# A change to a kernel

A Trainium2 kernel in Tile. Each change is traced through the code before it is run; then its result is given, and at the end why.

## The inputs

From the reference program:

~~~python
D_MODEL = 1024
BATCH = 1
SEQ = 2048
DEPTH = 1
DEC_BATCH = 8
DEC_SEQ = 8
PAST_LEN = 8192
PAGE_SIZE = 128
D_MIX = D_MODEL
D_A = D_MIX // 2
N_GROUPS_A = 4
GROUP_A = D_A // N_GROUPS_A
CHUNK = 128
D_B = D_MIX - D_A
N_HEADS_B = 8
HEAD_DIM = D_B // N_HEADS_B
PATTERNS = ((128, 1), (512, 4), (2048, 16))
WINDOW_MAX = 2048
BLK = 128
D_PLE = 256
EPS = 1e-6
NEG = -1e30
SCALE = HEAD_DIM ** -0.5
SPLITS = [D_A, 2 * D_A, 3 * D_A, 3 * D_A + D_B, 3 * D_A + 2 * D_B, 3 * D_A + 3 * D_B]
D_IN = 3 * D_A + 4 * D_B
kernel_name = "hymba_gmlp_dilated_attn_step"
_drawn_inputs = setup_inputs
def setup_inputs(seed: int = 0) -> dict:
    key = jax.random.key(seed)
    ks = jax.random.split(key, 24)
    wb = min(WINDOW_MAX, PAST_LEN)
    f = jnp.float32
    def nrm(k, shape, scale=1.0):
        return jax.random.normal(k, shape, f) * scale
    def gain(k, shape):
        return 1.0 + 0.02 * jax.random.normal(k, shape, f)
    return {
        "x_prompt": nrm(ks[0], (BATCH, SEQ, D_MODEL)),
        "x_sample": nrm(ks[1], (DEC_BATCH, DEC_SEQ, D_MODEL)),
        "cache_k": nrm(ks[2], (DEPTH, DEC_BATCH, wb, N_HEADS_B, HEAD_DIM)),
        "cache_v": nrm(ks[3], (DEPTH, DEC_BATCH, wb, N_HEADS_B, HEAD_DIM)),
        "p_prompt": nrm(ks[4], (DEPTH, BATCH, SEQ, D_PLE)),
        "p_sample": nrm(ks[5], (DEPTH, DEC_BATCH, DEC_SEQ, D_PLE)),
        "g_norm": gain(ks[6], (DEPTH, D_MODEL)),
        "w_in": nrm(ks[7], (DEPTH, D_MODEL, D_IN), D_MODEL ** -0.5),
        "w_s": nrm(ks[8], (DEPTH, N_GROUPS_A, CHUNK, CHUNK), CHUNK ** -0.5),
        "b_s": 1.0 + 0.02 * nrm(ks[9], (DEPTH, N_GROUPS_A, CHUNK)),
        "g_va": gain(ks[10], (DEPTH, N_GROUPS_A, GROUP_A)),
        "g_oa": gain(ks[11], (DEPTH, N_GROUPS_A, GROUP_A)),
        "g_q": gain(ks[12], (DEPTH, HEAD_DIM)),
        "g_k": gain(ks[13], (DEPTH, HEAD_DIM)),
        "g_ob": gain(ks[14], (DEPTH, N_HEADS_B, HEAD_DIM)),
        "w_out": nrm(ks[15], (DEPTH, D_MIX, D_MODEL), D_MIX ** -0.5),
        "w_ple": nrm(ks[16], (DEPTH, D_PLE, D_MODEL), D_PLE ** -0.5),
        "g_ple": gain(ks[17], (DEPTH, D_MODEL)),
        "w_ple_gate": nrm(ks[18], (DEPTH, D_MODEL, D_MODEL), D_MODEL ** -0.5),
    }
def setup_inputs(seed=0):
    import zlib
    import numpy as np
    out = dict(_drawn_inputs(seed))
    spreads = {}
    factors = {'g_norm': 2.709,
     'b_s': 64.0,
     'g_va': 7.29,
     'g_oa': 29.821,
     'g_q': 8.0,
     'g_k': 2.807,
     'g_ob': 32.973,
     'g_ple': 53.552}
    for name, (base, spread) in spreads.items():
        noise = np.random.default_rng([zlib.crc32(name.encode()), seed]).standard_normal(out[name].shape)
        drawn = base * np.exp(spread * noise) if base else spread * noise
        out[name] = __import__('jax').numpy.asarray(drawn.astype(out[name].dtype))
    for name, factor in factors.items():
        out[name] = (out[name] * factor).astype(out[name].dtype)
    return out
~~~

## The kernel

This version passes the check below. Parts that the changes do not touch are left out, as marked.

~~~python
import heapq
import itertools
import math
from contextlib import ExitStack, nullcontext
import concourse.bass as bass
import concourse.tile as tile
from concourse import bass_utils, mybir
from concourse.masks import make_identity
from concourse._compat import with_exitstack
F16 = mybir.dt.float16
F32 = mybir.dt.float32
BF16 = mybir.dt.bfloat16
I32 = mybir.dt.int32
# ... lines 14 to 18 left out
P = 128
D = 1024
T = 2048
NT = T // P
TS = 64
NB = 8
NH = 8
HD = 64
KT = D // P
EPS = 1e-6
# ... lines 29 to 32 left out
XS = 2.0 ** 10
VS = 2.0 ** -15
MAGIC = float(0x5F3759DF)
# ... lines 36 to 43 left out
P_LAG = 5500.0
T_LAG = 5500.0
# ... lines 46 to 49 left out
class Pump:
    def __init__(self, depth, lag, lag2):
        self.depth, self.lag, self.lag2 = depth, lag, lag2
        self.now = 0.0
        self.n = 0
        self.due = []
        self.units = []
        self.made = []
# ... lines 58 to 60 left out
        self.credit = 0.0
        self.rate = 0.8
        self.stretch = 1.0
    def later(self, dt, fn):
        heapq.heappush(self.due, (self.now + dt, self.n, fn))
        self.n += 1
    def unit(self, start, first, mid, second):
        self.units.append((start, first, mid, second))
    def _due(self):
        while self.due and self.due[0][0] <= self.now:
            heapq.heappop(self.due)[2]()
    def _step(self):
        while self.made and self.made[0][0] <= self.now and len(self.pend) < self.depth:
            _, mid, second = self.made.pop(0)
            mid()
            self.pend.append((self.now + self.lag2, second))
        if self.pend and self.pend[0][0] <= self.now:
            cost = self.pend.pop(0)[1]()
        elif self.units and len(self.made) < self.depth and self.units[0][0] <= self.now:
            _, first, mid, second = self.units.pop(0)
            cost = first()
            self.made.append((self.now + cost + self.lag, mid, second))
        elif self.units or self.made or self.pend or not self.back or self.ready > self.now:
            return None
        else:
            try:
                cost, wait = next(self.back[0])
                self.ready = self.now + cost + wait * self.stretch
            except StopIteration:
                self.back.pop(0)
                cost = 0.0
        self.now += cost
        self._due()
        return cost
    def tick(self, ns):
        self.now += ns
# ... lines 97 to 103 left out
    def run(self, until):
        while not until():
            if self._step() is None:
                t = [q[0][0] for q in (self.due, self.pend) if q]
                if self.made and len(self.pend) < self.depth:
                    t.append(self.made[0][0])
                if self.units and len(self.made) < self.depth:
                    t.append(self.units[0][0])
                if self.back and not (self.units or self.made or self.pend):
                    t.append(self.ready)
                self.now = max(self.now, min(t))
                self._due()
@with_exitstack
# ... lines 117 to 122 left out
):
# ... lines 124 to 143 left out
    cst = ctx.enter_context(tc.tile_pool(name="cst", bufs=1))
    sml = ctx.enter_context(tc.tile_pool(name="sml", bufs=4))
    drm = ctx.enter_context(tc.tile_pool(name="drm", bufs=1, space=DRAM))
    pump = Pump(3, P_LAG, T_LAG)
    uid = [0]
    def nm(s):
        uid[0] += 1
# ... lines 151 to 174 stand in the diff
        return y
    def bcast_load(t, src_ap, n, off=0):
# ... lines 177 to 185 stand in the diff
                            fill=NEG, base=0, channel_multiplier=-1)
    nc.gpsimd.affine_select(mask[:, 1, :], mask[:, 1, :], pattern=[[-1, P]], compare_op=ALU.is_ge,
                            fill=NEG, base=0, channel_multiplier=1)
    gno = cst.tile([P, KT], F32, name="gno")
    nc.sync.dma_start(gno, bass.AP(tensor=g_norm.tensor, offset=g_norm.offset, ap=[[1, P], [P, KT]]),
                      allow_slow_non_contiguous=True)
    gn2 = cst.tile([P, KT], F32, name="gn2")
    nc.vector.tensor_tensor(gn2, gno, gno, op=ALU.mult)
    gkS = cst.tile([P, HD], F32, name="gkS")
    gqS = cst.tile([P, HD], F32, name="gqS")
    bsT = cst.tile([P, 4], F32, name="bsT")
    nc.gpsimd.dma_start(bsT, bass.AP(tensor=b_s.tensor, offset=b_s.offset, ap=[[1, P], [P, 4]]),
                      allow_slow_non_contiguous=True)
    bsS = cst.tile([P, 4], F32, name="bsS")
    wsT = cst.tile([P, 4, 2, P], F16, name="wsT")
    cS = cst.tile([P, 1], F32, name="cS")
    bd8 = cst.tile([TS, 4, TS], F32, name="bd8")
    gqk = cst.tile([P, HD], F32, name="gqk")
# ... lines 204 to 212 left out
    qd = drm.tile([TS, 512], F32, name="qd")
    kd = drm.tile([TS, 512], F32, name="kd")
    vd = drm.tile([TS, 512], F32, name="vd")
    gzd = drm.tile([TS, 512], F32, name="gzd")
    q4 = ctx.enter_context(tc.tile_pool(name="q4", bufs=25))
    def q4t(shape, dt, name):
        return q4.tile(shape, dt, name=nm(name), tag="q4")
    wk = ctx.enter_context(tc.tile_pool(name="wk", bufs=2))
    ps = ctx.enter_context(tc.tile_pool(name="ps", bufs=2, space=PSUM))
    def pst(tag, bufs, name=None):
        return ps.tile([P, 512], F32, name=nm("ps" + tag), tag=tag, bufs=bufs)
# ... lines 224 to 230 stand in the diff
        bcast_load(gqB, g_q, HD)
        gkB = wk.tile([P, HD], F32, name="gkB", tag="sq", bufs=2)
        bcast_load(gkB, g_k, HD)
        nc.vector.tensor_scalar(gkS, gkB, 2.0 ** -12, None, op0=ALU.mult)
        nc.vector.tensor_scalar(gqS, gqB, SCALE * 2.0 ** -12, None, op0=ALU.mult)
        gg = wk.tile([P, HD], F32, name="gg", tag="th", bufs=2)
        nc.vector.tensor_tensor(gg, gqB, gkB, op=ALU.mult)
        s2 = small(1, "s2s")
        g2 = wk.tile([P, HD], F32, name="g2", tag="th", bufs=2)
        nc.vector.scalar_tensor_tensor(g2, gg, 1.0, gg, op0=ALU.mult, op1=ALU.mult, accum_out=s2)
        nc.vector.tensor_scalar(s2, s2, 1e-30, None, op0=ALU.max)
        y2 = rsqrt(s2, 1)
        nc.vector.tensor_scalar(gqk, gg, y2, None, op0=ALU.mult)
        nc.vector.tensor_scalar(psc, s2, y2, SCALE * 2.0 ** -24, op0=ALU.mult, op1=ALU.mult)
        nc.vector.tensor_scalar(nsc, psc, -1.0, None, op0=ALU.mult)
    def prep_consts():
# ... lines 247 to 251 left out
        col = small(1)
# ... lines 253 to 260 left out
        pt = pst("t", 1)
# ... lines 262 to 285 left out
    def wprep(kind, i, fast=False, room=None):
        c0, ns = (1536, 4) if kind == "B" else (0, 3)
        ncol = P * ns
        st = []
        for kp in range(4):
            t = room[:, kp] if room is not None else q4t([P, 2, 512], F32, "wst")
            for k2 in range(2):
                r0 = (2 * kp + k2) * P
                src = win[r0:r0 + P, c0:c0 + 512 * ns].rearrange("p (s c) -> p s c", c=512)[:, :, P * i:P * i + P]
# ... lines 295 to 300 left out
        ss = small(KT, "wss", 2)
# ... lines 302 to 314 left out
        col = small(1)
        wlast["sum"] = nc.vector.tensor_reduce(col, ss, axis=AX.X, op=ALU.add)
        yield 0.0
        sg = allsum(col)
        y = scales(sg, -10.0)
        gS = small(KT, "gS", 2)
        nc.vector.tensor_scalar(gS, gno, y[:, 0:1], None, op0=ALU.mult)
        sc = small(8, "wsc", 3)
        nc.vector.tensor_copy(sc[:, 0:2], y)
# ... lines 324 to 329 stand in the diff
            w = q4t([P, 2, 2, 512], F16, "wt")
            for k2 in range(2):
                kt = 2 * kp + k2
                src = st[kp][:, k2, :ncol]
                wlast["hi"] = nc.scalar.activation(w[:, k2, 0, :ncol], src, AF.Copy, scale=gS[:, kt:kt + 1])
                wlast["lo"] = nc.vector.scalar_tensor_tensor(w[:, k2, 1, :ncol], src, gS[:, kt:kt + 1],
                                                             w[:, k2, 0, :ncol], op0=ALU.mult, op1=ALU.subtract)
            wt.append(w)
            yield 0.0
        chunks[kind, i] = (wt, sc, ncol)
# ... lines 340 to 342 left out
    def xload(j):
        m = P if j < NT else TS
        if j < NX:
            xst.append(room[:, 4 + j] if j < 2 else q4t([P, D], F32, "xst"))
        nc.sync.dma_start(xst[j % NX][:m], xp[j * P:j * P + m] if j < NT else xsm)
    def xnorm(j, *behind_):
        m = P if j < NT else TS
        xt = xst[j % NX]
        hl = q4t([P, 2, D], F16, "xhl")
# ... lines 352 to 359 stand in the diff
        xt = xst[j % NX]
        hl, y = xhl[j]
        with after(*behind_):
            nc.scalar.activation(hl[:m, 0], xt[:m], AF.Copy, scale=y)
            nc.vector.scalar_tensor_tensor(hl[:m, 1], xt[:m], y, hl[:m, 0], op0=ALU.mult, op1=ALU.subtract)
        xhl[j] = hl
    def xtrans(j):
        m = P if j < NT else TS
        hl = xhl.pop(j)
# ... lines 369 to 390 left out
    def fold(g, n, tag, bufs=2):
        c = wk.tile([P, 512], F32, name=nm("fold"), tag=tag, bufs=bufs)
        nc.scalar.activation(c[TS:, :n], g[TS:, :n], AF.Copy)
        nc.sync.dma_start(c[:TS, :n], c[TS:, :n])
        def end():
            nc.vector.tensor_tensor(c[:TS, :n], c[:TS, :n], g[:TS, :n], op=ALU.add)
            return c
        return end
    kq = {}
# ... lines 400 to 406 stand in the diff
        v_open.append(0)
        raw = wk.tile([P, 4, 256], F32, name=nm("raw"), tag="raw", bufs=2)
        v16 = wk.tile([P, 4, 258], F16, name=nm("v16"), tag="v16", bufs=3)
        vo = wk.tile([P, 4, P], F32, name=nm("vo"), tag="tmpA", bufs=2)
        gz = wk.tile([P, 4, P], F32, name=nm("gz"), tag="gz", bufs=2)
        vv = v16.rearrange("p j (h c) -> p j h c", h=2)
        nc.vector.memset(vv[:, :, :, 64:65], 1.0)
        return dict(raw=raw, ss=ss, v16=v16, vv=vv, vo=vo, gz=gz, n=njt, m=m, jg=jg, hp=hp)
    def b_evac(G, q, g, sc):
# ... lines 416 to 418 left out
        sq = wk.tile([P, 256], F32, name=nm("sq"), tag="sq", bufs=2)
        nc.scalar.activation(sq[:m], g[:m, 0:256], AF.Square)
        nc.vector.tensor_reduce(G["ss"][:m, q * 4:(q + 1) * 4], sq[:m].rearrange("p (a d) -> p a d", d=HD),
                                axis=AX.X, op=ALU.add)
        if m == P:
            gv = g[:, 256:384].rearrange("p (h d) -> p h d", h=2)
            vh = G["vv"][:, q, :, 0:64]
            nc.scalar.activation(vh, gv, AF.Copy, scale=VS)
            nc.vector.scalar_tensor_tensor(G["vv"][:, q, :, 65:129], gv, VS, vh, op0=ALU.mult, op1=ALU.subtract)
        nc.scalar.activation(G["vo"][:m, q, :], g[:m, 256:384], AF.Copy, scale=sc[:m, 1:2])
        th = wk.tile([P, P], F32, name=nm("th"), tag="th", bufs=2)
        nc.scalar.activation(th[:m], g[:m, 384:512], AF.Tanh, scale=sc[:m, 2:3])
        nc.vector.scalar_tensor_tensor(G["gz"][:m, q, :], th[:m], 1.0, g[:m, 384:512], op0=ALU.add, op1=ALU.mult)
    def b_norm(G, sc, gch):
# ... lines 433 to 455 stand in the diff
            nc.sync.dma_start(rows(kwin, c0, P), ko)
            nc.sync.dma_start(rows(vwin, c0, P), G["vo"])
            nc.sync.dma_start(rows(vscr[hp], 0, 258), G["v16"])
            nc.sync.dma_start(rows(zscr[hp], 0, P), G["gz"])
        else:
            gs = G["gz"][:m, 0, :]
            nc.vector.tensor_scalar(gs, gs, sc[:m, 2:3], None, op0=ALU.mult)
            qo, ko, vo = G["raw"][:m, 0, 0:128], G["raw"][:m, 0, 128:256], G["vo"][:m, 0, :]
            nc.sync.dma_start(knew[:, c0:c0 + P], ko)
            nc.sync.dma_start(kd[:, c0:c0 + P], ko)
# ... lines 466 to 468 left out
            nc.sync.dma_start(gzd[:, c0:c0 + P], gs)
    def b_trans(G):
        jg = G["jg"]
        qk2 = kq[G["hp"]]
# ... lines 473 to 488 stand in the diff
    def a_group(g, jg, njt, m):
        ss = small(4, "ass", 2)
        if m == P:
# ... lines 492 to 498 stand in the diff
    def a_evac(G, q, g, sc):
        m = G["m"]
        nc.scalar.activation(G["ua"][:m, q, :], g[:m, 0:256], AF.Copy)
        nc.scalar.activation(G["gz"][:m, q, :], g[:m, 128:256], AF.Square, accum_out=G["ss"][:m, q:q + 1])
        th = wk.tile([P, P], F32, name=nm("th"), tag="th", bufs=2)
        nc.scalar.activation(th[:m], g[:m, 256:384], AF.Tanh, scale=sc[:m, 2:3])
        nc.vector.scalar_tensor_tensor(G["gz"][:m, q, :], th[:m], 1.0, g[:m, 256:384], op0=ALU.add, op1=ALU.mult)
    def a_norm(G, sc, gch):
# ... lines 507 to 518 stand in the diff
            v3 = vhl.rearrange("p a (j c) -> p a j c", c=P)
            nc.scalar.activation(v3[:, 0], va, AF.Copy)
            nc.vector.tensor_tensor(v3[:, 1], va, v3[:, 0], op=ALU.subtract)
            G["vh"], G["vl"] = vh, vl
        else:
            vn = wk.tile([P, P], F32, name=nm("vn"), tag="th", bufs=2)
            nc.vector.tensor_tensor(vn[:m], va[:, 0, :], gch[:m, 1, :], op=ALU.mult)
            nc.sync.dma_start(vanew[:, c0:c0 + P], vn[:m])
    def a_mix(G, sc, gch):
# ... lines 528 to 530 left out
        if m == P:
            with behind():
# ... lines 533 to 546 stand in the diff
            nc.scalar.activation(G["u"][:m, q, :], t[:, q, :], AF.Square, accum_out=s2[:m, q:q + 1])
        ms = small(4, "ams", 2)
# ... lines 549 to 556 stand in the diff
            nc.sync.dma_start(cats[:, c0:c0 + P], t[:, 0, :])
    def vload(hp, pat, grp):
        t = wk.tile([P, 4, 258], F16, name=nm("vt"), tag="v", bufs=3)
        if pat == 2:
            src = vscr[hp][grp * 512:(grp + 1) * 512].rearrange("(p j) c -> p j c", j=4)
        else:
            src = vscr[hp].rearrange("(p g j) c -> g p j c", g=4, j=4)[grp]
        nc.sync.dma_start(t, src)
        vt[hp, pat, grp] = t
    vt = {}
# ... lines 567 to 601 stand in the diff
                nc.sync.dma_start(o["pT"][:, :2 * o["n"] // P, :], o["pc"][:, :2 * o["n"]], transpose=True)
            def second(pat=pat, g=g, sub=sub, o=o):
                with behind():
                    cost = stage_c(hp, pat, g, sub, o["r"], o["pT"])
                if pat == 1 and (sub[0][0] == 0 and g or sub[0][0] == 3 and g == 3):
                    v_open.pop(0)
                if grp is None and sub[0][0] == 2 and g == 3:
                    pump.later(R_LAG, lambda: comb(0))
                return cost
            pump.unit(start, first, mid, second)
        def comb(jg):
            got = comb_load(hp, jg)
            def work():
                combine(hp, jg, sc, *got)
                if jg < 3:
                    pump.later(R_LAG, lambda: comb(jg + 1))
# ... lines 618 to 624 stand in the diff
        sm = wk.tile([P, 512], F32, name=nm("sm"), tag="sm", bufs=2)
        smv = sm[:, :ns * 2 * kw]
        sm4 = smv.rearrange("p (s h k) -> p s h k", s=ns, h=2)
# ... lines 628 to 635 stand in the diff
                i = 2 * s + h
                nc.vector.tensor_tensor_reduce(sm4[:, s, h], pss[:, s, h], mk, 1.0, -3.0e38,
                                               op0=ALU.add, op1=ALU.max, accum_out=mx[:, i:i + 1])
        sl = sub[0][0]
        nb = r[:, sl:sl + ns, :, HD + 1]
        nc.vector.tensor_scalar(nb, mx[:, :2 * ns].rearrange("p (s h) -> p s h", h=2), nsc, LNP,
                                op0=ALU.mult, op1=ALU.add)
        for s in range(ns):
            for h in range(2):
                nc.scalar.activation(sm4[:, s, h], sm4[:, s, h], AF.Exp, bias=r[:, sl + s, h, HD + 1:HD + 2], scale=psc)
        n = ns * 2 * kw
        pc = wk.tile([P, 1024], F16, name=nm("pc"), tag="pc", bufs=3)
        nc.vector.tensor_copy(pc[:, :n], smv)
        nc.vector.tensor_tensor(pc[:, n:2 * n], smv, pc[:, :n], op=ALU.subtract)
        return pc, n, 4 * ns * (kw * 0.416 + 8)
# ... lines 651 to 655 left out
        for s, (slot, prev, _, _) in enumerate(sub):
# ... lines 657 to 683 left out
    def comb_load(hp, jg):
        rows = lambda t, w: t[jg * 512:(jg + 1) * 512, 0:w].rearrange("(j p) c -> p j c", p=P)
        rr = []
# ... lines 687 to 690 left out
        gz = wk.tile([P, 4, P], F32, name=nm("gzl"), tag="gzl", bufs=1)
        nc.sync.dma_start(gz, rows(zscr[hp], P))
        return rr, gz
    def combine(hp, jg, sc, rr, gz):
        e = small(24, "e24", 2).rearrange("p (i a) -> p i a", i=3)
        nb = [t[:, :, HD + 1] for t in rr]
        mn = small(8, "mn8", 2)
        nc.vector.tensor_tensor(mn, nb[0], nb[1], op=ALU.min)
        nc.vector.tensor_tensor(mn, mn, nb[2], op=ALU.min)
        for i in range(3):
            nc.vector.tensor_tensor(e[:, i, :], mn, nb[i], op=ALU.subtract)
# ... lines 702 to 715 stand in the diff
        nc.vector.tensor_tensor(dn, rr[0][:, :, 64], rr[0][:, :, 64], op=ALU.mult)
        nc.vector.tensor_scalar(dn, dn, sc[:, 4:5], None, op0=ALU.mult)
# ... lines 718 to 726 stand in the diff
    def wprep3(src, nkt, label):
        nkp = nkt // 2
        ss = small(16, "w3s", 2)
        st = []
        for kp in range(nkp):
            for hf in range(2):
                t = q4t([P, 2, 512], F32, "w3st")
                nc.sync.dma_start(t, src[kp * 256:(kp + 1) * 256, hf * 512:(hf + 1) * 512]
                                  .rearrange("(k p) c -> p k c", p=P))
                st.append(t)
# ... lines 737 to 744 left out
        col = small(1)
# ... lines 746 to 749 left out
        sc = small(4, "w3c", 4)
# ... lines 751 to 770 left out
    def halves_T(t, nk, m, label):
# ... lines 772 to 774 left out
        else:
            hl = wk.tile([P, 2, nk * P], F16, name=nm("hl3"), tag="v16", bufs=3)
# ... lines 777 to 805 left out
    def p3_load(j):
# ... lines 807 to 811 left out
        pt = wk.tile([P, 256], F32, name=nm("p3"), tag="sq", bufs=2)
# ... lines 813 to 828 left out
    def p3_out(j):
        s = S[j]
        m = s["m"]
        o, inv, _ = s.pop("catT")
# ... lines 833 to 836 left out
        for hf in range(2):
            sl = slice(hf * 512, hf * 512 + 512)
# ... lines 839 to 842 left out
    def p3_ple(j):
        s = S[j]
# ... lines 845 to 862 stand in the diff
            nc.vector.scalar_tensor_tensor(e[:m, sl], gs[hf][:m], y, C["gple"][:m, sl], op0=ALU.mult, op1=ALU.mult)
        s["e"] = e
    def p3_gate(j, end=False):
        s = S[j]
        m = s["m"]
        o, inv, _ = s.pop("hT")
        gs = gemm2(o, KT, wg, m, ((0, 0), (1, 0), (0, 1), (1, 1))) if end else gemm2(o, KT, wg, m)
        cm = small(1, "cmg")
        nc.vector.tensor_scalar(cm[:m], inv[:m], sg[:m, 1:2], 0.5, op0=ALU.mult, op1=ALU.mult)
        t = wk.tile([P, D], F32, name=nm("tg"), tag="raw", bufs=2)
# ... lines 873 to 884 left out
        at = [0]
# ... lines 886 to 918 left out
    C = {}
# ... lines 920 to 968 left out
    def sample(hp):
# ... lines 970 to 973 left out
        qs, ks, vs, kT, s3, wn, w3, wnT, o = (C[k] for k in ("qs", "ks", "vs", "kT", "s3", "wn", "w3", "wnT", "o"))
# ... lines 975 to 983 left out
        def load(name, src, tag="v"):
# ... lines 985 to 989 left out
        pt = pst("t", 1)
# ... lines 991 to 1055 left out
        pt = pst("t", 1)
        for c in range(4):
            nc.tensor.transpose(pt[:, c * P:(c + 1) * P], w5[:, c * P:(c + 1) * P], ident)
        for par, wz in ((0, wzE), (1, wzO)):
            src = pt.rearrange("p (c j r x) -> p c j r x", c=4, j=4, r=2)
# ... lines 1061 to 1064 left out
        pt = pst("t", 1)
        nc.tensor.transpose(pt[:96, 0:P], w3, ident)
        nc.tensor.transpose(pt[:TS, P:2 * P], wn, ident)
        for par, wz in ((0, w3E), (1, w3O)):
            src = pt[:96, 0:P].rearrange("p (j r x) -> p j r x", j=4, r=2)
# ... lines 1070 to 1081 left out
        for i, quad in enumerate(quads):
            V = Vs.pop(0)
            V3s.append(load3(i))
            with behind():
                for c in range(4):
                    for b, v in zip(quad, V):
                        q0 = 32 * (b // 2)
# ... lines 1089 to 1098 left out
        for th in range(2):
            acc = pst("o", 2)
            for i, quad in enumerate(quads):
# ... lines 1102 to 1104 left out
                with behind():
                    for b, v in zip(quad, V3):
                        q0 = 32 * (b // 2)
# ... lines 1108 to 1122 left out
        nc.vector.tensor_scalar(den, den, EPS, None, op0=ALU.mult)
# ... lines 1124 to 1130 left out
    def all_samples():
        C.update(carve())
        bcast_load(C["gple"], g_ple, D)
        samp_consts()
        for hp in range(4):
            yield from sample(hp)
# ... lines 1137 to 1149 stand in the diff
    xst = []
    xload(0)
# ... lines 1152 to 1157 left out
    for _ in range(5):
# ... lines 1159 to 1163 left out
    for _ in range(2):
        next(w0)
    xhalves(1, wlast["hi"], wlast["lo"])
    for _ in w0:
        pass
    folded = {}
    for ci, (kind, i) in enumerate(order):
        wt, sc, ncol = chunks[kind, i]
        held = []
# ... lines 1173 to 1176 left out
        pump.rate = 0.6
        pump.stretch = S_0
        gch = gains.pop() if ci else None
        G = None
        for j in range(NT + 1):
# ... lines 1182 to 1201 left out
            if ci == 0 and j == 2:
                gain_load(*order[0])
                gch = gains.pop()
            if j == 6 and ci + 1 < len(order):
                gain_load(*order[ci + 1])
            if j % 4 == 0:
                mk = b_group if kind == "B" else a_group
                G = mk(i, j // 4, 4, P) if j < NT else mk(i, 4, 1, TS)
            g = gemm(j, wt, ncol)
            if ci + 1 < len(order):
                for _ in range(1 if ci else FIRST_PREP[j]):
                    next(nxt, None)
            else:
                for _ in range(LAST_PREP[j]):
                    if next(nxt, None):
                        break
                if j == 14:
                    pump.run(lambda: joined.get(3))
                    ring["cat"].append(q4t([P, D], F32, "cat"))
                    ring["x"].append(q4t([P, D], F32, "x3"))
                    p3_load(0)
                elif j == 15:
                    p3_cat(0)
            if j == NT:
                def end(G=G, f=fold(g, ncol, "tmpA"), sc=sc, gch=gch, kind=kind, i=i):
                    if kind == "B":
                        b_evac(G, 0, f(), sc)
                        b_norm(G, sc, gch)
                        if i == 3:
                            pump.back.append(all_samples())
                    else:
                        a_evac(G, 0, f(), sc)
                        a_norm(G, sc, gch)
                        pump.later(MIX_LAG, lambda: a_mix(G, sc, gch))
                    folded[kind, i] = True
                pump.later(T_LAG, end)
                continue
            if kind == "B":
# ... lines 1240 to 1254 left out
                    kq[i] = wk.tile([P, 6, T], F16, name=nm("qk2"), tag="qk2", bufs=1)
# ... lines 1256 to 1265 left out
    pump.rate = 0.5
    pump.stretch = S_1
# ... lines 1268 to 1270 left out
    for _ in range(2):
# ... lines 1272 to 1302 left out
def kernel(**inputs):
# ... lines 1304 to 1310 left out
    for name in _INS:
        a = _np.ascontiguousarray(inputs[name])
        arrays[f"in_{name}_dram"] = a
        args.append(nc.dram_tensor(f"in_{name}_dram", a.shape, _mybir.dt.from_np(a.dtype), kind="ExternalInput").ap())
    for i, (shape, dtype) in enumerate(_OUTS):
        dt = _mybir.dt.from_np(_np.dtype(dtype))
        args.append(nc.dram_tensor(f"out_{i}_dram", shape, dt, kind="ExternalOutput").ap())
# ... lines 1318 to 1321 left out
~~~

## The check

Each version is built for the chip and then run in the instruction-level simulator with its race detector on. The run must end, and the outputs must be finite and agree with the reference within bounds. A version can fail by a data race, a semaphore race, a deadlock, NaN or inf, wrong values, a read of memory that it has not written, or a refusal by the build. The simulator fills memory that was never written with NaN and refuses most reads of bytes that still belong to an earlier tile. Tile gives a tile its slot at its first write; tiles of one tag take their slots in the order in which the code first writes them, while other ready work may be reordered; a deadlock over slots is found when the kernel is built.

## Change 1, to the kernel above

~~~diff
--- before.py
+++ after.py
@@ -151,24 +151,16 @@
         return f"{s}_{uid[0]}"
     def small(n, tag=None, bufs=4, p=P):
         return sml.tile([P, n], F32, name=nm("sm"), tag=tag or f"s{n}", bufs=bufs)
-    def rsqrt(src, n, p=P, mul=1.0):
+    def rsqrt(src, n, p=P):
         y = small(n, f"rsy{n}")[:p]
-        t = small(n, f"rst{n}", 2)[:p]
-        nc.vector.tensor_scalar(y.bitcast(I32), src.bitcast(I32), -0.5, MAGIC, op0=ALU.mult, op1=ALU.add)
-        nc.vector.tensor_tensor(t, y, y, op=ALU.mult)
-        nc.vector.tensor_tensor(t, t, src, op=ALU.mult)
-        nc.vector.scalar_tensor_tensor(t, t, -10.0 / 3.0, t, op0=ALU.add, op1=ALU.mult)
-        nc.vector.scalar_tensor_tensor(y, t, 5.0, y, op0=ALU.add, op1=ALU.mult)
-        nc.vector.tensor_tensor(t, y, y, op=ALU.mult)
-        nc.vector.scalar_tensor_tensor(t, t, -0.5 * 0.375 ** 3 * mul, src, op0=ALU.mult, op1=ALU.mult)
-        nc.vector.scalar_tensor_tensor(y, t, 1.5 * 0.375 * mul, y, op0=ALU.add, op1=ALU.mult)
+        nc.gpsimd.tensor_tensor(y, src, mhalf[:p, :n], op=ALU.pow)
         return y
     def scales(sg, low):
-        sgs = small(1, "sgs")
+        sgs = small(1, "sgs", 2)
         nc.vector.tensor_scalar(sgs, sg, 1e-30, None, op0=ALU.max)
-        e = small(1, "sge").bitcast(I32)
+        e = small(1, "sge", 2).bitcast(I32)
         nc.vector.tensor_scalar(e, sgs.bitcast(I32), -(2.0 ** -24), MAGIC * 2.0 ** -23, op0=ALU.mult, op1=ALU.add)
-        y = small(2, "sgy")
+        y = small(2, "sgy", 3)
         yi = y.bitcast(I32)
         nc.vector.tensor_scalar(yi[:, 0:1], e, 15.0, 2.0 ** 23, op0=ALU.add, op1=ALU.mult)
         nc.vector.tensor_scalar(yi[:, 1:2], e, 254.0 - 15.0 + low, -(2.0 ** 23), op0=ALU.subtract, op1=ALU.mult)
@@ -177,9 +169,11 @@
         nc.gpsimd.dma_start(t, bass.AP(tensor=src_ap.tensor, offset=src_ap.offset + off, ap=[[0, P], [1, n]]))
     ident = cst.tile([P, P], F32, name="ident")
     make_identity(nc, ident)
-    ones = cst.tile([P, P], F32, name="ones")
+    ones = cst.tile([P, 1], F32, name="ones")
     nc.gpsimd.memset(ones, 1.0)
     nc.scalar.activation(small(1), ones[:, 0:1], AF.Square)
+    mhalf = cst.tile([P, 16], F32, name="mhalf")
+    nc.gpsimd.memset(mhalf, -0.5)
     mask = cst.tile([P, 2, P], BF16, name="mask")
     nc.gpsimd.memset(mask, 0.0)
     nc.gpsimd.affine_select(mask[:, 0, :], mask[:, 0, :], pattern=[[1, P]], compare_op=ALU.is_ge,
@@ -224,7 +218,7 @@
     xT = {}
     def allsum(col):
         pt = pst("o", 2)
-        nc.tensor.matmul(pt[:, 0:1], lhsT=ones, rhs=col, start=True, stop=True)
+        nc.tensor.matmul(pt[:, 0:1], lhsT=ones.to_broadcast([P, P]), rhs=col, start=True, stop=True)
         return pt[:, 0:1]
     def prep_qk():
         gqB = wk.tile([P, HD], F32, name="gqB", tag="sq", bufs=2)
@@ -324,6 +318,7 @@
         nc.vector.tensor_scalar(sc[:, 2:3], sc[:, 1:2], 0.5, None, op0=ALU.mult)
         nc.vector.tensor_scalar(sc[:, 3:4], sc[:, 0:1], sc[:, 0:1], XS * XS * EPS, op0=ALU.mult, op1=ALU.mult)
         nc.vector.tensor_scalar(sc[:, 4:5], sc[:, 3:4], VS * VS, None, op0=ALU.mult)
+        nc.vector.tensor_scalar(sc[:, 5:6], sc[:, 3:4], 2.0 ** -24, None, op0=ALU.mult)
         yield 0.0
         wt = []
         for kp in range(4):
@@ -352,8 +347,8 @@
         s2 = small(1, "xs2")
         with after(*behind_):
             xsq[j] = nc.scalar.activation(hl[:m, 1].bitcast(BF16), xt[:m], AF.Square, accum_out=s2[:m])
-            nc.vector.tensor_scalar(s2[:m], s2[:m], 1.0 / D, EPS, op0=ALU.mult, op1=ALU.add)
-            y = rsqrt(s2[:m], 1, m, XS)
+            nc.vector.tensor_scalar(s2[:m], s2[:m], XS ** -2 / D, XS ** -2 * EPS, op0=ALU.mult, op1=ALU.add)
+            y = rsqrt(s2[:m], 1, m)
         xhl[j] = hl, y
     def xhalves(j, *behind_):
         m = P if j < NT else TS
@@ -400,7 +395,7 @@
     def b_group(hp, jg, njt, m):
         ss = small(16, "bss", 2)
         if m < P:
-            t = wk.tile([P, 512], F32, name=nm("sb"), tag="sb", bufs=1)
+            t = wk.tile([P, 512], F32, name=nm("sb"), tag="gz", bufs=2)
             cut = lambda a, b: t[:, a:b].unsqueeze(1)
             return dict(raw=cut(0, 256), vo=cut(256, 384), gz=cut(384, 512), ss=ss, n=njt, m=m, jg=jg, hp=hp)
         pump.run(lambda: len(v_open) < 3)
@@ -433,23 +428,29 @@
         m, n, hp, jg = G["m"], G["n"], G["hp"], G["jg"]
         c0 = hp * P
         ms = small(16, "bms", 2)
-        nc.vector.tensor_scalar(ms[:m, :4 * n], G["ss"][:m, :4 * n], 1.0 / HD, sc[:m, 3:4], op0=ALU.mult, op1=ALU.add)
-        y = rsqrt(ms[:m, :4 * n], 4 * n, m, 2.0 ** 12)
-        rv = G["raw"][:m, :n, :].rearrange("p j (a d) -> p (j a) d", d=HD)
-        nc.gpsimd.tensor_tensor(rv, rv, y.unsqueeze(2).to_broadcast([m, 4 * n, HD]), op=ALU.mult)
+        nc.vector.tensor_scalar(ms[:m, :4 * n], G["ss"][:m, :4 * n], 2.0 ** -24 / HD, sc[:m, 5:6], op0=ALU.mult, op1=ALU.add)
+        y = rsqrt(ms[:m, :4 * n], 4 * n, m)
+        y4 = y.rearrange("p (j a) -> p j a", a=4)
         kv = G["raw"][:m, :n, 128:256].rearrange("p j (h d) -> p j h d", d=HD)
         qv = G["raw"][:m, :n, 0:128].rearrange("p j (h d) -> p j h d", d=HD)
         if m == P:
             ko = wk.tile([P, 4, P], F32, name=nm("ko"), tag="tmpA", bufs=2)
             for q in range(n):
-                nc.gpsimd.tensor_tensor(ko[:, q, :].rearrange("p (h d) -> p h d", d=HD), kv[:, q],
+                for h in range(2):
+                    nc.vector.scalar_tensor_tensor(qv[:, q, h], qv[:, q, h], y4[:, q, h:h + 1], gqk,
+                                                   op0=ALU.mult, op1=ALU.mult)
+                nc.vector.tensor_tensor(kv[:, q], kv[:, q], y4[:, q, 2:4].unsqueeze(2).to_broadcast([P, 2, HD]),
+                                        op=ALU.mult)
+                nc.vector.tensor_tensor(ko[:, q, :].rearrange("p (h d) -> p h d", d=HD), kv[:, q],
                                         gkS.unsqueeze(1).to_broadcast([P, 2, HD]), op=ALU.mult)
-                nc.gpsimd.tensor_tensor(qv[:, q], qv[:, q], gqk.unsqueeze(1).to_broadcast([P, 2, HD]), op=ALU.mult)
-        else:
-            nc.gpsimd.tensor_tensor(kv[:, 0], kv[:, 0], gkS[:m].unsqueeze(1).to_broadcast([m, 2, HD]), op=ALU.mult)
-            nc.gpsimd.tensor_tensor(qv[:, 0], qv[:, 0], gqS[:m].unsqueeze(1).to_broadcast([m, 2, HD]), op=ALU.mult)
+        else:
+            for h in range(2):
+                nc.vector.scalar_tensor_tensor(qv[:, 0, h], qv[:, 0, h], y4[:, 0, h:h + 1], gqS[:m],
+                                               op0=ALU.mult, op1=ALU.mult)
+                nc.vector.scalar_tensor_tensor(kv[:, 0, h], kv[:, 0, h], y4[:, 0, h + 2:h + 3], gkS[:m],
+                                               op0=ALU.mult, op1=ALU.mult)
         gzv = G["gz"][:m, :n, :]
-        nc.gpsimd.tensor_tensor(gzv, gzv, gch[:m, 0, :].unsqueeze(1).to_broadcast([m, n, P]), op=ALU.mult)
+        nc.vector.tensor_tensor(gzv, gzv, gch[:m, 0, :].unsqueeze(1).to_broadcast([m, n, P]), op=ALU.mult)
         if m == P:
             r0 = jg * 512
             rows = lambda t, a, w: t[r0:r0 + 512, a:a + w].rearrange("(j p) c -> p j c", p=P)
@@ -473,16 +474,16 @@
         raw = G["raw"].rearrange("p j (a h d) -> p j a h d", a=2, h=2)
         for q0 in (0, 2):
             qkc = wk.tile([P, 2, 768], F16, name=nm("qkc"), tag="hl", bufs=2)
-            qv = qkc[:, :, 0:256].rearrange("p j (h c d) -> p j h c d", h=2, c=2)
-            k_h = qkc[:, :, 256:512].rearrange("p j (h c d) -> p j h c d", h=2, c=2)
-            k_l = qkc[:, :, 512:768].rearrange("p j (h c d) -> p j h c d", h=2, c=2)
+            q_h = qkc[:, :, 0:256].rearrange("p j (h c d) -> p j h c d", h=2, c=2)
+            q_l = qkc[:, :, 256:512].rearrange("p j (h c d) -> p j h c d", h=2, c=2)
+            kv = qkc[:, :, 512:768].rearrange("p j (h c d) -> p j h c d", h=2, c=2)
             for q in range(2):
                 qs, ks = raw[:, q0 + q, 0], raw[:, q0 + q, 1]
-                kd_ = ks.unsqueeze(2).to_broadcast([P, 2, 2, HD])
-                nc.scalar.activation(qv[:, q, :, 0, :], qs, AF.Copy)
-                nc.scalar.activation(k_h[:, q], kd_, AF.Copy)
-                nc.vector.tensor_tensor(qv[:, q, :, 1, :], qs, qv[:, q, :, 0, :], op=ALU.subtract)
-                nc.vector.tensor_tensor(k_l[:, q], kd_, k_h[:, q], op=ALU.subtract)
+                qd_ = qs.unsqueeze(2).to_broadcast([P, 2, 2, HD])
+                nc.scalar.activation(kv[:, q, :, 0, :], ks, AF.Copy)
+                nc.scalar.activation(q_h[:, q], qd_, AF.Copy)
+                nc.vector.tensor_tensor(kv[:, q, :, 1, :], ks, kv[:, q, :, 0, :], op=ALU.subtract)
+                nc.vector.tensor_tensor(q_l[:, q], qd_, q_h[:, q], op=ALU.subtract)
             for q in range(2):
                 j = jg * 4 + q0 + q
                 nc.sync.dma_start(qk2[:, :, j * P:(j + 1) * P], qkc[:, q, :], transpose=True)
@@ -492,7 +493,7 @@
             ua = wk.tile([P, 4, 256], F32, name=nm("ua"), tag="raw", bufs=2)
             gz = wk.tile([P, 4, P], F32, name=nm("agz"), tag="gz", bufs=2)
         else:
-            t = wk.tile([P, 512], F32, name=nm("sb"), tag="sb", bufs=1)
+            t = wk.tile([P, 512], F32, name=nm("sb"), tag="gz", bufs=2)
             ua, gz = t[:, 0:256].unsqueeze(1), t[:, 256:384].unsqueeze(1)
         u, va = ua[:, :, 0:128], ua[:, :, 128:256]
         return dict(ua=ua, u=u, va=va, gz=gz, ss=ss, n=njt, m=m, jg=jg, g=g)
@@ -507,12 +508,13 @@
         m, n, g = G["m"], G["n"], G["g"]
         c0 = g * P
         ms = small(4, "ams", 2)
-        nc.vector.tensor_scalar(ms[:m, :n], G["ss"][:m, :n], 1.0 / P, sc[:m, 3:4], op0=ALU.mult, op1=ALU.add)
-        y = rsqrt(ms[:m, :n], n, m, 2.0 ** 12 if m == P else 1.0)
+        f, e = (2.0 ** -24, sc[:m, 5:6]) if m == P else (1.0, sc[:m, 3:4])
+        nc.vector.tensor_scalar(ms[:m, :n], G["ss"][:m, :n], f / P, e, op0=ALU.mult, op1=ALU.add)
+        y = rsqrt(ms[:m, :n], n, m)
         va = G["va"][:m, :n, :]
         gz = G["gz"][:m, :n, :]
-        nc.gpsimd.tensor_tensor(gz, gz, gch[:m, 0, :].unsqueeze(1).to_broadcast([m, n, P]), op=ALU.mult)
-        nc.gpsimd.tensor_tensor(va, va, y.unsqueeze(2).to_broadcast([m, n, P]), op=ALU.mult)
+        nc.vector.tensor_tensor(gz, gz, gch[:m, 0, :].unsqueeze(1).to_broadcast([m, n, P]), op=ALU.mult)
+        nc.vector.tensor_tensor(va, va, y.unsqueeze(2).to_broadcast([m, n, P]), op=ALU.mult)
         if m == P:
             vhl = wk.tile([P, 2, 512], F16, name=nm("vhl"), tag="hl", bufs=2)
             vh, vl = vhl[:, 0], vhl[:, 1]
@@ -533,14 +535,15 @@
                 nc.tensor.matmul(pm, lhsT=wsT[:, g, 0, :], rhs=G["vh"], start=True, stop=False)
             nc.tensor.matmul(pm, lhsT=wsT[:, g, 0, :], rhs=G["vl"], start=False, stop=False)
             nc.tensor.matmul(pm, lhsT=wsT[:, g, 1, :], rhs=G["vh"], start=False, stop=True)
-            gg, bb = gch[:, 2, :], bsT
+            bb, mul = bsT, cS
         else:
             with behind():
                 nc.tensor.matmul(pm[:m, 0:P], lhsT=bd8[:, g, :], rhs=G["va"][:m, 0, :], start=True, stop=True)
-            gg, bb = gch[:, 1, :], bsS
+            bb, mul = bsS, 1.0
         pv = pm[:m, :n * P].rearrange("p (j c) -> p j c", c=P)
         t = G["va"][:m, :n, :]
-        nc.vector.tensor_tensor(t, pv, gg[:m].unsqueeze(1).to_broadcast([m, n, P]), op=ALU.mult)
+        nc.vector.scalar_tensor_tensor(t, pv, mul, gch[:m, 1, :].unsqueeze(1).to_broadcast([m, n, P]),
+                                       op0=ALU.mult, op1=ALU.mult)
         nc.vector.scalar_tensor_tensor(t, t, bb[:m, g:g + 1], G["u"][:m, :n, :], op0=ALU.add, op1=ALU.mult)
         s2 = small(4, "as2", 2)
         for q in range(n):
@@ -549,8 +552,8 @@
         nc.vector.tensor_scalar(ms[:m, :n], s2[:m, :n], 1.0 / P, sc[:m, 3:4], op0=ALU.mult, op1=ALU.add)
         y = rsqrt(ms[:m, :n], n, m)
         nc.vector.tensor_scalar(y, y, sc[:m, 2:3], None, op0=ALU.mult)
-        nc.gpsimd.tensor_tensor(t, t, G["gz"][:m, :n, :], op=ALU.mult)
-        nc.gpsimd.tensor_tensor(t, t, y.unsqueeze(2).to_broadcast([m, n, P]), op=ALU.mult)
+        for q in range(n):
+            nc.vector.scalar_tensor_tensor(t[:, q], t[:, q], y[:, q:q + 1], G["gz"][:m, q, :], op0=ALU.mult, op1=ALU.mult)
         if m == P:
             nc.sync.dma_start(catd[jg][:, c0:c0 + P].rearrange("(j p) c -> p j c", p=P), t)
         else:
@@ -567,35 +570,52 @@
     done = {}
     joined = {}
     v_open = []
+    kcs = {}
     def attn(hp, sc, grp):
         start = pump.now + QK_LAG
         qk2 = kq[hp]
-        Q, KH, KL = qk2[:, 0:2], qk2[:, 2:4], qk2[:, 4:6]
+        QH, QL, K = qk2[:, 0:2], qk2[:, 2:4], qk2[:, 4:6]
+        kc = kcs.setdefault(hp, {})
+        def gather(pat, g):
+            t = wk.tile([P, 2, 4, P], F16, name=nm("kc"), tag="kc", bufs=2)
+            src = K[:, :, g * 512:(g + 1) * 512].rearrange("p h (i c) -> p h c i", c=4) if pat == 2 else \
+                K.rearrange("p h (i c) -> p h c i", c=16)[:, :, 4 * g:4 * g + 4]
+            for h in range(2):
+                nc.scalar.activation(t[:, h], src[:, h], AF.Copy)
+            kc[pat, g] = t
         steps = []
         if grp is None:
             for c in range(0, 16, 2):
-                steps.append((3, c // 4, [(c % 4 + s, False, slice(c + s, T, 16), slice(c + s, T, 16))
+                steps.append((3, c // 4, [(c % 4 + s, False, slice(c + s, T, 16), [(3, c // 4, c % 4 + s)])
                                           for s in range(2)]))
         else:
             n = grp
             for j in range(4 * n, 4 * n + 4):
                 steps.append((1, n, [(j % 4, j > 0, slice(j * P, (j + 1) * P),
-                                      slice(max(j - 1, 0) * P, (j + 1) * P))]))
+                                      [slice(max(j - 1, 0) * P, (j + 1) * P)])]))
             for c in range(4):
                 steps.append((2, n, [(c, n > 0, slice(n * 512 + c, (n + 1) * 512, 4),
-                                      slice(max(n - 1, 0) * 512 + c, (n + 1) * 512, 4))]))
+                                      [(2, m, c) for m in range(max(n - 1, 0), n + 1)])]))
         rec = {}
         for pat, g, sub in steps:
             o = {}
             def first(pat=pat, g=g, sub=sub, o=o):
-                if sub[0][0] == 0:
+                slot = sub[0][0]
+                if pat == 1 and slot == 2:
+                    gather(2, g)
+                if pat == 3 and (g, slot) == (0, 0):
+                    gather(3, 0)
+                elif pat == 3 and slot and g < 3:
+                    gather(3, g + 1)
+                if slot == 0:
                     if pat != 1:
                         vload(hp, pat, g)
                     rec[pat] = wk.tile([P, 4, 2, RW], F32, name=nm("rec"), tag="rec", bufs=2)
                 o["r"] = rec[pat]
+                keys = lambda h, k: K[:, h, k] if isinstance(k, slice) else kcs[hp][k[0], k[1]][:, h, k[2]]
                 if grp is None and sub[0][0] == 2 and g == 3:
                     done[hp] = True
-                o["pc"], o["n"], cost = scores(Q, KH, KL, o["r"], sub)
+                o["pc"], o["n"], cost = scores(QH, QL, keys, o["r"], sub)
                 return cost
             def mid(o=o):
                 o["pT"] = wk.tile([P, 8, P], F16, name=nm("pT"), tag="pT", bufs=3)
@@ -618,7 +638,7 @@
                 else:
                     joined[hp] = True
             pump.later(R_LAG, work)
-    def scores(Q, KH, KL, r, sub):
+    def scores(QH, QL, keys, r, sub):
         ns = len(sub)
         kw = 2 * P if sub[0][1] else P
         pss = pst("s", 2)[:, :ns * 2 * kw].rearrange("p (s h k) -> p s h k", s=ns, h=2)
@@ -628,8 +648,11 @@
         mx = small(4, "mx", 3)
         for s, (slot, prev, qs, ks) in enumerate(sub):
             for h in range(2):
-                nc.tensor.matmul(pss[:, s, h], lhsT=Q[:, h, qs], rhs=KH[:, h, ks], start=True, stop=False)
-                nc.tensor.matmul(pss[:, s, h], lhsT=Q[:, h, qs], rhs=KL[:, h, ks], start=False, stop=True)
+                n, w = len(ks), kw // len(ks)
+                for i, Q in enumerate((QH, QL)):
+                    for b, k in enumerate(ks):
+                        nc.tensor.matmul(pss[:, s, h, b * w:(b + 1) * w], lhsT=Q[:, h, qs], rhs=keys(h, k),
+                                         start=(i == 0 and b == 0), stop=(i == 1 and b == n - 1))
         mk = mask.rearrange("p a k -> p (a k)")[:, 2 * P - kw:]
         for s in range(ns):
             for h in range(2):
@@ -702,14 +725,14 @@
         ef = e.rearrange("p i a -> p (i a)")
         nc.scalar.activation(ef, ef, AF.Exp)
         t0 = rr[0][:, :, 0:65]
-        for i in range(3):
-            ti = rr[i][:, :, 0:65]
-            nc.gpsimd.tensor_tensor(ti, ti, e[:, i, :].unsqueeze(2).to_broadcast([P, 8, 65]), op=ALU.mult)
+        nc.vector.tensor_tensor(t0, t0, e[:, 0, :].unsqueeze(2).to_broadcast([P, 8, 65]), op=ALU.mult)
         for i in (1, 2):
-            nc.gpsimd.tensor_tensor(t0, t0, rr[i][:, :, 0:65], op=ALU.add)
+            for a in range(8):
+                nc.vector.scalar_tensor_tensor(t0[:, a], rr[i][:, a, 0:65], e[:, i, a:a + 1], t0[:, a],
+                                               op0=ALU.mult, op1=ALU.add)
         o = rr[0][:, :, 0:64]
         sq = rr[1][:, :, 0:64]
-        nc.gpsimd.tensor_tensor(sq, o, o, op=ALU.mult)
+        nc.scalar.activation(sq, o, AF.Square)
         ss = small(8, "css", 2)
         nc.vector.tensor_reduce(ss, sq, axis=AX.X, op=ALU.add)
         dn = small(8, "cdn", 2)
@@ -718,9 +741,9 @@
         nc.vector.scalar_tensor_tensor(dn, ss, 1.0 / HD, dn, op0=ALU.mult, op1=ALU.add)
         y = rsqrt(dn, 8)
         nc.vector.tensor_scalar(y, y, sc[:, 2:3], None, op0=ALU.mult)
-        nc.gpsimd.tensor_tensor(o, o, y.unsqueeze(2).to_broadcast([P, 8, HD]), op=ALU.mult)
         g8 = gz.rearrange("p j (h d) -> p (j h) d", h=2)
-        nc.gpsimd.tensor_tensor(g8, o, g8, op=ALU.mult)
+        for a in range(8):
+            nc.vector.scalar_tensor_tensor(g8[:, a], o[:, a], y[:, a:a + 1], g8[:, a], op0=ALU.mult, op1=ALU.mult)
         c0 = 512 + hp * P
         nc.sync.dma_start(catd[jg][:, c0:c0 + P].rearrange("(j p) c -> p j c", p=P), gz)
     big = {}
@@ -845,18 +868,18 @@
         m = s["m"]
         o, inv, r = s.pop("pT")
         gs = gemm2(o, 2, wpl, m)
-        s2 = small(2, "es2")
+        s2 = small(2, "es2", 2)
         for hf in range(2):
             junk = wk.tile([P, 512], BF16, name=nm("ej"), tag="junk", bufs=1)
             nc.scalar.activation(junk[:m], gs[hf][:m], AF.Square, accum_out=s2[:m, hf:hf + 1])
-        ic = small(1, "eic")
+        ic = small(1, "eic", 2)
         nc.vector.tensor_tensor(ic[:m], r[:m], spl[:m, 0:1], op=ALU.mult)
         nc.vector.tensor_tensor(ic[:m], ic[:m], ic[:m], op=ALU.mult)
-        ms = small(1, "ems")
+        ms = small(1, "ems", 2)
         nc.vector.tensor_tensor(ms[:m], s2[:m, 0:1], s2[:m, 1:2], op=ALU.add)
-        nc.vector.tensor_scalar(ms[:m], ms[:m], 1.0 / D, None, op0=ALU.mult)
-        nc.vector.scalar_tensor_tensor(ms[:m], ic[:m], EPS, ms[:m], op0=ALU.mult, op1=ALU.add)
-        y = rsqrt(ms[:m], 1, m, 0.5)
+        nc.vector.tensor_scalar(ms[:m], ms[:m], 4.0 / D, None, op0=ALU.mult)
+        nc.vector.scalar_tensor_tensor(ms[:m], ic[:m], 4.0 * EPS, ms[:m], op0=ALU.mult, op1=ALU.add)
+        y = rsqrt(ms[:m], 1, m)
         e = wk.tile([P, D], F32, name=nm("e"), tag="raw", bufs=2)
         for hf in range(2):
             sl = slice(hf * 512, hf * 512 + 512)
@@ -1137,13 +1160,12 @@
     ring = dict(cat=[], x=[])
     gains = []
     def gain_load(kind, i):
-        gch = wk.tile([P, 3, P], F32, name=nm("gch"), tag="gch", bufs=2)
+        gch = wk.tile([P, 2, P], F32, name=nm("gch"), tag="gch", bufs=2)
         if kind == "B":
             bcast_load(gch[:, 0, :], g_ob, P, i * P)
         else:
             bcast_load(gch[:, 0, :], g_oa, P, i * P)
             bcast_load(gch[:, 1, :], g_va, P, i * P)
-            nc.vector.tensor_scalar(gch[:, 2, :], gch[:, 1, :], cS, None, op0=ALU.mult)
         gains.append(gch)
     order = [("A", 0), ("B", 0), ("B", 1), ("A", 1), ("B", 2), ("B", 3), ("A", 2), ("A", 3)]
     room = wk.tile([P, 6, D], F32, name="room", tag="qk2", bufs=1)
~~~

### Trace

1. Hunks in order.
- `rsqrt`: one Pool `pow` against new `mhalf[:p, :n]`. Tags `rst*` go, the `mul` argument goes, and `sgs`, `sge`, `sgy` have fewer buffers.
- `ones` shrinks to [P,1], and `allsum` broadcasts it as lhsT. `mhalf` [P,16] is added.
- `wprep` writes new column `sc[:, 5:6]`.
- `xnorm` puts XS into the mean.
- Tag `sb` is dropped; those tiles join tag `gz`, bufs 2.
- `b_norm`: Pool work becomes DVE work with per-head scalars `y4`.
- `b_trans`: Q is now duplicated, K stacked.
- `a_norm`, `a_mix`: engines change, `cS` becomes a scalar.
- `attn`, `scores`: new tag `kc` bufs 2, key lists, split accumulation.
- `combine`: fused loops. `p3_ple`: factor 4, fewer buffers. `gain_load`: two rows, not three.

2. `rsqrt`: is the operand legal for Pool? Printed callers pass `s2`, `ms` and `dn`, all from `sml`, hence SBUF, and `y` is SBUF too; no PSUM operand reaches Pool. Widths are 1, 4, 8 and 16 at most (4*n with n=4), so `mhalf[:p, :16]` covers them. `nc.gpsimd.memset(mhalf, -0.5)` sits at top level, before any printed call. Arguments are positive, through added eps or max 1e-30. The Trainium skill does not say whether Pool has `pow`. Callers in left-out lines cannot be checked for `mul` or a larger n.

3. Do the removed `mul` factors come back?
- `xnorm`: mean times XS**-2 gives XS/rms, as before.
- `b_norm`: `2.0 ** -24 / HD` with `sc[:, 5:6]` = sc3·2^-24 gives 2^12/rms.
- `a_norm`: 2^-24 for m==P, else 1.0 with `sc[:, 3:4]`; both match.
- `p3_ple`: 4/D and 4·EPS give the half.
`sc` is `small(8, ...)`, so column 5 exists, and it is written in `wprep` before `chunks` is set.

4. `allsum`: lhsT is ones read with step 0, [P,P], rhs [P,1]. The result row is the sum over partitions on every output partition, as before. The SBUF page puts partitions in dim 0 and an element step after it; step 0 on the free dim respects that. Other uses of `ones` in left-out lines are not visible.

5. Smaller small-tile rings: `sgs` and `e` die within `scales`. `y` of `sgy` is read in `wprep` by `gS` and the copy into `sc`, soon after. The `wprep3` body is left out. In `p3_ple`, `s2`, `ic`, `ms` are read only inside the function, so two buffers suffice.

6. `b_norm`, m==P: `y4` is [P,4,4]; q heads take columns 0 and 1, k heads 2:4. The q result is q·y·gqk; k becomes k·y in place; `ko` is k·y·gkS. Formerly `rv` was scaled by y first and q and k then likewise. For q=0 and q=3 slices stay inside [P,4,256]. For m=64: `y4[:, 0, h:h + 1]` with gqS and `h + 2` with gkS; same product. Scalars and tensors start at partition 0, so the quadrant warning of the VectorE page does not apply. gkS, gqS and gqk are written in `prep_qk`.

7. `b_trans`: 768 columns become six blocks of 128. Blocks 0-1 are q_h with c=0 and 1 equal, 2-3 q_l the same, 4-5 k hi over k lo. `attn` takes QH=0:2, QL=2:4, K=4:6. The contraction gives qh·(kh+kl)+ql·(kh+kl): the full product, equal to the old sum. `kv[:, q, :, 0, :]` is written before the subtraction reads it.

8. `gather` indices. Pattern 2: group g's 512 columns viewed (i c), c=4, so kc[h,c,i] is column g·512+c+4i, the old stride-4 slice. Pattern 3: c=16, classes 4g..4g+3, looked up at `(3, c // 4, c % 4 + s)`. For c=6, s=1: group 1, slot 3, class 7. Right. For n=2 the list is m=1 then 2, the old order of keys, so the mask still fits. For n=0 it is one block with kw=128.

9. Is each key there before its reader, and does the two-slot ring hold? Units run FIFO. Group n's pattern 1 slot 2 gathers (2,n), ahead of pattern 2. (2,2) takes the slot of (2,0), last read in group 1's pattern 2, which is earlier code. (3,0) takes (2,2), last read in group 3's pattern 2; (3,1), made at slot 2 of g=0, takes (2,3), likewise finished; (3,2) at g=1 slot 2 takes (3,0), last read at g=0 slot 2. The next head's (2,0) takes (3,2), also finished. Every last reader precedes the new write in code, so no cycle and no stale read.

10. PSUM accumulation in `scores`. `pss` is at most 512 fp32, one bank. With two key blocks: QH b0 has start and clears the bank's bits; QH b1 has no start, finds its bits clear and overwrites; QL b0 and b1 accumulate. Could b1 hit set bits? Only if it ran ahead of b0's start. The PSUM page says a start clears the whole 2 KiB bank, and the TensorE page states matmuls complete in program order. The next (s,h) start clears the bits of finished groups only, not their data. This closes.

11. `a_mix`: `(pv*cS)*gch[:,1]` equals pv times the old third row; one PSUM input only. cS is allocated in `cst`; its writer lies in left-out lines, though the old `gain_load` already read it earlier than this. For B, row 1 is neither loaded nor read. The final loop gives t·y·gz per q.

12. `combine`: t0 is scaled by e0, then for each a, rr[i]·e+t0, 65 columns including the denominator. `sq` overwrites rr[1] after its last read. `g8` = o·y·g8. Same values.

13. Space, per partition. Added: kc 2·2048=4096, mhalf 64. Freed: sb 2048, ones 508, gch 2·512=1024, printed `rst` tags, and smaller rings. At 32-byte padding, rst1/4/8 give 64 each and rst16 128 (320); sgs 64, sge 64, sgy 32; es2, eic, ems 192. Freed sum 4252 against 4160 added: no growth. Unpadded, freed is about 3868, growth about 292. The total itself cannot be formed.

14. `sb` in `gz`: can two slots jam? Sizes agree, 2048 bytes. Around a chunk's end, order is X (jg 3), the sample tile S, then the next chunk's Y and Z, with S and Y possibly swapped. For B, X's readers end at `b_norm`, before S. For A, X is read until `a_mix`, MIX_LAG later, and S until its own mix; Y's or Z's first write may come earlier in code than those. X's mix does not need Y or Z as data, so Tile can issue it first unless a `behind` edge on a gemm waits for PSUM that Y's evacuation frees. MIX_LAG, the normal evacuation and `behind` are left out; this stays a possible deadlock, not shown.

15. Weighing: no certain fault; arithmetic, indices and written bits agree. Residual risks are the `gz` ring (D) and Pool `pow`, or space (H). The riskiest new access is the start-less QH write to key block 1, closed by `start=(i == 0 and b == 0)` clearing its whole bank. The forecast is a pass.

Verdict before the run: it passes the check (chance of passing: 75 in 100).

### Result

The version deadlocked.

~~~text
DeadlockException: Deadlock detected!
Tile v16_404_2333 (needed by I-2336, InstMemset from kernel.py::408) is waiting for a slot of tag 'v16' of pool 'wk' (bufs=3); all of that tag's slots are held by v16_199_1162, v16_245_1431, v16_323_1830.
Tile gch_271_1560 (needed by I-1561, InstDMACopy from kernel.py::169) is waiting for a slot of tag 'gch' of pool 'wk' (bufs=2); all of that tag's slots are held by gch_100_566, gch_68_380.
Tile sb_191_1124 (needed by I-1217, InstActivation from kernel.py::502) is waiting for a slot of tag 'gz' of pool 'wk' (bufs=2); all of that tag's slots are held by agz_156_926, gz_201_1164.
Tile psg_248_1435 (needed by I-1436, InstMatmult from kernel.py::380) is waiting for a slot of tag 'g' of pool 'ps' (bufs=3); all of that tag's slots are held by psg_209_1213, psg_223_1289, psg_228_1328.
Tile wst_508_2959 (needed by I-2960, InstDMACopy from kernel.py::290) is waiting for a slot of tag 'q4' of pool 'q4' (bufs=25); all of that tag's slots are held by wst_507_2956, wt_185_1104, wt_193_1142, wt_194_1147, wt_196_1155, wt_313_1765, wt_332_1894, wt_352_2000, wt_373_2102, xT_106_608, xT_119_680, xT_128_768, xT_134_810, xT_140_852, xT_153_922, xT_162_962, xT_30_204, xT_41_247, xT_45_258, xT_57_326, xT_67_378, xT_74_422, xT_84_479, xT_93_523, xT_99_564.
Tile pT_300_1691 (needed by I-1692, InstDmaTransposeAnt from kernel.py::622) is waiting for a slot of tag 'pT' of pool 'wk' (bufs=3); all of that tag's slots are held by pT_273_1579, pT_278_1596, pT_285_1618.
Tile pc_306_1721 (needed by I-1722, InstTensorCopy from kernel.py::671) is waiting for a slot of tag 'pc' of pool 'wk' (bufs=3); all of that tag's slots are held by pc_277_1593, pc_284_1613, pc_289_1632.
If the tiles on a line above must be live at the same time, raise bufs= for their tag or give some of them another tag.
  line 1340, in kernel: with _tile.TileContext(nc, schedule_with_timeline_sim=True) as tc:
~~~

## Trying a fix

Step 14 of the trace already found this ring as a possible deadlock. `sb_191_1124`, first written by I-1217 in `a_evac`, waits for tag `gz` with `bufs=2`; its slots are held by `agz_156_926`, the old chunk's last group, and `gz_201_1164`, the next chunk's first. Three tiles overlap.

~~~diff
--- before.py
+++ after.py
@@ -396,5 +396,5 @@
         ss = small(16, "bss", 2)
         if m < P:
-            t = wk.tile([P, 512], F32, name=nm("sb"), tag="gz", bufs=2)
+            t = wk.tile([P, 512], F32, name=nm("sb"), tag="sm", bufs=2)
             cut = lambda a, b: t[:, a:b].unsqueeze(1)
             return dict(raw=cut(0, 256), vo=cut(256, 384), gz=cut(384, 512), ss=ss, n=njt, m=m, jg=jg, hp=hp)
@@ -494,5 +494,5 @@
             gz = wk.tile([P, 4, P], F32, name=nm("agz"), tag="gz", bufs=2)
         else:
-            t = wk.tile([P, 512], F32, name=nm("sb"), tag="gz", bufs=2)
+            t = wk.tile([P, 512], F32, name=nm("sb"), tag="sm", bufs=2)
             ua, gz = t[:, 0:256].unsqueeze(1), t[:, 256:384].unsqueeze(1)
         u, va = ua[:, :, 0:128], ua[:, :, 128:256]
~~~

Tag `sm` already has two slots of 2048 bytes, so the space total stays. Each `sm` tile in `scores` has its last use inside that call; beside one sample tile at most one of them is live in code order, and the waits of these tiles point backwards in the code. Tag `gz` returns to its earlier users. The risks are a long-lived `sm` user in left-out lines, or a fault the deadlock hid, such as Pool `pow` or the `kc` ring. A pass is more likely than not. Chance of passing: 72 in 100.

The patched version passed the check.

The run confirms that with the sample tile out of `gz` the build orders the program and the outputs pass; it was not run on a chip. It also tests the left-out users of `sm`, which the forecast names as a risk. The patch cures the fault for the check. While a sample tile lives, `scores` has one `sm` slot left, so some overlap of score tiles is given up. A third `gz` buffer, costing 2048 bytes, is an untested alternative.

## Why change 1 failed

A ring is safe when it has a slot for every tile whose first write comes, in the code, before the release of the older ones. With fewer slots the build depends on whether an older tile's release can be issued ahead of the waiting write; here it could not. This follows from Tile's slot rule: the slot comes at the first write, and the tiles of one tag keep the code's order, while other ready work may be reordered. Before the change, the sample tile had `tag="sb", bufs=1`, so its late first write took nothing from the groups in `gz`.

On a chip. The build stops while the instructions are being ordered, so no program exists and nothing reaches a chip.

The trace in hindsight. Step 14 found the place and left it open. It wrote that the next group's "first write may come earlier in code", but leaned on "X's mix does not need Y or Z as data, so Tile can issue it first", excepted only a `behind` edge that waits for PSUM, and closed with "this stays a possible deadlock, not shown". Absence of a data edge was taken as freedom to issue. The exception about PSUM was not followed up; the message also lists the gemm tile `psg_248_1435` waiting while all three slots of tag `g` are held, but that does not show that such an edge held the mix. Which edge kept the old group's mix from being issued cannot be read off, since the call of that mix, `MIX_LAG` and `behind` are in left-out lines. Step 15 then called it a residual risk and forecast a pass.

The printed code already gave the warning: `pump.later(T_LAG, end)` with `T_LAG = 5500.0` delays the sample's first write, and `pump.later(MIX_LAG, ...)` delays its own mix. The other doubt of step 15, Pool `pow` or space, did not come true: the patched version keeps both the `pow` and the `kc` ring and passed.

Step 13 mixes paddings: with 32-byte padding, `ones` frees 480 bytes, not 508, so the freed sum is 4224 against 4160 added. Its finding of no growth under padding still holds.

To carry over. When a tile with a delayed first write is moved into another tag's ring, list the tiles of that tag live between the delay and the release, in order of first write. If they outnumber `bufs`, a missing data edge does not show that the older tile can be freed.
